# A change to a kernel

A Trainium2 kernel in Tile. Each change is traced through the code before it is run; then its result is given, and at the end why.

## The inputs

From the reference program:

~~~python
D_MODEL = 1024
BATCH = 1
SEQ = 1024
DEPTH = 1
MEM_LEN = 256
N_BRANCH = 4
BRANCH_WIDTH = D_MODEL // 4
RW_HEADS = 4
RW_HEAD_DIM = BRANCH_WIDTH // RW_HEADS
RW_DECAY_RANK = 64
RW_AAA_RANK = 64
RW_GATE_RANK = 160
RW_LN_EPS = 64e-5
RW_SHIFT_COLS = 3 * BRANCH_WIDTH + RW_DECAY_RANK + RW_AAA_RANK + RW_GATE_RANK
CONV_CH = BRANCH_WIDTH
CONV_WIDTH = 31
GLA_HEADS = 4
GLA_DK = BRANCH_WIDTH // 2 // GLA_HEADS
GLA_DV = BRANCH_WIDTH // GLA_HEADS
GLA_GATE_RANK = 16
GLA_TAU = 16.0
GLA_CHUNK = 64
GLA_EPS = 1e-5
FOX_HEADS = 4
FOX_HEAD_DIM = BRANCH_WIDTH // FOX_HEADS
FOX_BLOCK = 128
XA_HEADS = 4
XA_HEAD_DIM = D_MODEL // XA_HEADS
D_FF = ((8 * D_MODEL + 3 * 256 - 1) // (3 * 256)) * 256
ALPHA = (2.0 * DEPTH) ** 0.25
BETA = (8.0 * DEPTH) ** -0.25
LN_EPS = 1e-5
D_IN = sum(COL_SIZES)
kernel_name = "hybrid_rwkv7_conv_gla_fox_deepnorm"
_first_inputs = setup_inputs
_narrow_inputs = setup_inputs
~~~

The reference program's inputs, by name, type and shape:

~~~text
x: float32 [1, 1024, 1024]
mem: float32 [1, 256, 1024]
w_in: float32 [1, 1024, 7220]
rw_mu: float32 [1, 1056]
rw_w0: float32 [1, 256]
rw_w2: float32 [1, 64, 256]
rw_a0: float32 [1, 256]
rw_a2: float32 [1, 64, 256]
rw_g2: float32 [1, 160, 256]
rw_kk: float32 [1, 256]
rw_ka: float32 [1, 256]
rw_rk: float32 [1, 4, 64]
rw_ln_g: float32 [1, 256]
rw_ln_b: float32 [1, 256]
rw_up: float32 [1, 256, 1024]
cv_w: float32 [1, 31, 256]
cv_b: float32 [1, 256]
cv_ln_g: float32 [1, 256]
cv_ln_b: float32 [1, 256]
cv_up: float32 [1, 256, 1024]
gla_a2: float32 [1, 16, 128]
gla_ab: float32 [1, 128]
gla_ln_g: float32 [1, 256]
gla_up: float32 [1, 256, 1024]
fox_bf: float32 [1, 4]
fox_up: float32 [1, 256, 1024]
gate_b: float32 [1, 4, 1024]
w_out: float32 [1, 1024, 1024]
xa_wq: float32 [1, 1024, 1024]
xa_wk: float32 [1, 1024, 1024]
xa_wv: float32 [1, 1024, 1024]
xa_wo: float32 [1, 1024, 1024]
ffn_w1: float32 [1, 1024, 2816]
ffn_w3: float32 [1, 1024, 2816]
ffn_w2: float32 [1, 2816, 1024]
ln_g: float32 [1, 3, 1024]
ln_b: float32 [1, 3, 1024]
~~~

## The kernel

This version passes the check below. Parts that the changes do not touch are left out, as marked.

~~~python
import itertools
import math
from contextlib import ExitStack
import numpy as np
import concourse.bass as bass
import concourse.tile as tile
from concourse import mybir
from concourse._compat import with_exitstack
F32 = mybir.dt.float32
F32R = mybir.dt.float32r
BF16 = mybir.dt.bfloat16
U32 = mybir.dt.uint32
# ... lines 13 to 17 left out
DRAM = bass.MemoryType.DRAM
P = 128
T = 1024
D = 1024
KD = D // P
TH = 512
MEM = 256
NFF = 2816 // P
ALPHA = 2.0 ** 0.25
# ... lines 27 to 50 left out
def _consts():
# ... lines 52 to 54 left out
    def put(name, a):
        c[:, CC[name]:CC[name] + a.shape[1]] = a
# ... lines 57 to 76 left out
def hybrid_kernel(ctx, tc, io, out):
    nc = tc.nc
    mm = nc.tensor.matmul
    tt = nc.vector.tensor_tensor
    stt = nc.vector.scalar_tensor_tensor
# ... lines 82 to 84 left out
    wp = ctx.enter_context(tc.tile_pool(name="wp", bufs=2))
    pA = ctx.enter_context(tc.tile_pool(name="pA", bufs=16))
    pB = ctx.enter_context(tc.tile_pool(name="pB", bufs=9))
    pM = ctx.enter_context(tc.tile_pool(name="pM", bufs=8))
    stg = ctx.enter_context(tc.tile_pool(name="stg", bufs=3))
    cq_stack = ExitStack()
    cq = cq_stack.enter_context(tc.tile_pool(name="cq", bufs=1))
    dp = ctx.enter_context(tc.tile_pool(name="dp", bufs=1, space=DRAM))
    psg = ctx.enter_context(tc.tile_pool(name="psg", bufs=2, space=PSUM))
    bank = [0]
    def gps(name, shape=(P, TH), both=True):
        bank[0] = 1 - bank[0] if both else 0
        return psg.tile(list(shape), F32, tag=("g", "g2")[bank[0]], name=name)
# ... lines 98 to 111 left out
    def pc(name, i=0):
        return par[:, PC[name] + i:PC[name] + i + 1]
    ident = C("ident")
    hcol = C("bones")[:, 0::64]
    def load_consts():
# ... lines 117 to 125 left out
        nc.sync.dma_start(lv, io["levels"])
# ... lines 127 to 129 left out
        nc.sync.dma_start(cf, io["consts"][:, CC["ce"]:])
        nc.scalar.copy(ce, cf)
    def split(hi, lo, src, eng=nc.vector):
        nc.scalar.copy(hi, src)
        eng.tensor_tensor(out=lo, in0=src, in1=hi.bitcast(F32), op=ALU.subtract)
    def weight(src, pool=wp, th="whi", tl="wlo", eng=nc.vector, rp=wp, tr="raw"):
        raw = rp.tile([P, D], F32, tag=tr, name="wraw")
        nc.sync.dma_start(raw, src)
        hi = pool.tile([P, D], F32R, tag=th, name="whi")
        lo = pool.tile([P, D], F32R, tag=tl, name="wlo")
        split(hi, lo, raw, eng)
        return hi, lo
    def mm3(ps, pairs, start=True, stop=True, lag=99):
        n = len(pairs)
        for i in range(n + min(lag, n)):
            if i < n:
                mm(ps, lhsT=pairs[i][0], rhs=pairs[i][2], start=start and i == 0, stop=False)
            if i >= min(lag, n):
                lh, ll, rh, rl = pairs[i - min(lag, n)]
                mm(ps, lhsT=ll, rhs=rh, start=False, stop=False)
                latest[0] = mm(ps, lhsT=lh, rhs=rl, start=False, stop=stop and i == n + min(lag, n) - 1)
        return latest[0]
    latest = [None]
    def queued():
        return tc.issue_after(latest[0].ins)
    def drain(gen, n=None):
        while n is None or n > 0:
# ... lines 157 to 162 stand in the diff
        res = []
        for g in gens:
            next(g)
        yield
        for g in gens:
            drain(collect(g, res))
        return res
    def weave(fill, streams, n=1, idle=0, gate=None):
        live = [[g, None] for g in streams]
        while live or idle > 0:
            if not live:
                idle -= 1
            drain(fill, n)
            left = []
            for g in live:
                if g[1] is None or gate() >= g[1]:
                    with queued():
                        g[1] = next(g[0], g)
                if g[1] is not g:
                    left.append(g)
            live = left
    def run(gen):
        while True:
            try:
                next(gen)
            except StopIteration as e:
                return e.value
    def rstd(srcs, col, alloc, op, const, minus=(), order=ExitStack):
# ... lines 191 to 193 left out
        with order():
# ... lines 195 to 207 left out
        tt(out=e, in0=r, in1=r, op=ALU.mult)
        tt(out=e, in0=e, in1=v, op=ALU.mult)
        tsc(out=e, in0=e, scalar1=-0.5, scalar2=1.5, op0=ALU.mult, op1=ALU.add)
        tt(out=r, in0=r, in1=e, op=ALU.mult)
# ... lines 212 to 220 left out
    def hs(hf):
        return slice(hf * TH, (hf + 1) * TH)
    warm = stg.tile([P, TH], F32, tag="stg", name="warm")
    nc.vector.memset(warm, 0.0)
    ps = gps("ps_warm")
    for _ in range(3):
        mm(ps, lhsT=warm[:, 0:P], rhs=warm, start=True, stop=True)
    w_first = weight(io["wblk"][0])
    nc.sync.dma_start(par, io["params"])
    xraw = [pM.tile([P, T], F32, tag="M", name="xraw") for _ in range(KD)]
    xh = [pA.tile([P, T], F32R, tag="A", name="xh") for _ in range(KD)]
    xl = [pA.tile([P, T], F32R, tag="A", name="xl") for _ in range(KD)]
    for hf in range(2):
# ... lines 234 to 238 left out
    def project(src, evac, w=None, pieces=1, both=True):
        wh, wl = w or weight(src)
        for hf in range(2):
# ... lines 242 to 250 left out
    rkv = {n: [pB.tile([P, 2, TH], F32, tag="B", name=f"{n}{hf}") for hf in range(2)] for n in "rkv"}
    lo_in = {n: pB.tile([P, T], F32, tag="B", name=n) for n in ("xwa", "xg", "misc")}
# ... lines 253 to 262 left out
        tt(out=d0[:, 1:TH], in0=raw[:, 0:TH - 1], in1=raw[:, 1:TH], op=ALU.subtract)
        tt(out=d1, in0=raw[:, TH - 1:T - 1], in1=raw[:, TH:T], op=ALU.subtract)
        stt(out=d0, in0=d0, scalar=pc("mu", bi), in1=raw[:, 0:TH], op0=ALU.mult, op1=ALU.add)
        stt(out=d1, in0=d1, scalar=pc("mu", bi), in1=raw[:, TH:T], op0=ALU.mult, op1=ALU.add)
# ... lines 267 to 271 left out
    HK = KD // 2
    class Sevens:
        def __init__(self, ring, maker):
            self.ring, self.maker, self.made, self.used = ring, maker(self), [], 0
        def piece(self, src):
            pool, tag = self.ring[len(self.made) % len(self.ring)]
            t = pool.tile([P, 2, TH], F32R, tag=tag, name="piece")
            split(t[:, 0], t[:, 1], src)
            return t
        def top_up(self, n=99):
            while n > 0 and len(self.made) - self.used < len(self.ring):
                t = next(self.maker, None)
                if t is None:
                    return
                self.made.append(t)
                n -= 1
        def product(self, rh, alloc):
            self.top_up()
            ps = alloc()
            w, (h, l) = self.made[self.used], rh
            mm3(ps, [(w[:, 0, k * P:(k + 1) * P], w[:, 1, k * P:(k + 1) * P], h[k], l[k]) for k in range(HK)])
            self.used += 1
            return ps
        def seven(self, rhs, alloc, term, done):
            u, v = term()
            nc.scalar.copy(u, self.product(rhs[0], alloc))
            done(0, 0, u, self.product(rhs[1], alloc))
            tt(out=u, in0=u, in1=self.product(rhs[2], alloc), op=ALU.add)
            tt(out=v, in0=u, in1=self.product(rhs[3], alloc), op=ALU.add)
            ps = self.product(rhs[4], alloc)
            tt(out=u, in0=u, in1=ps, op=ALU.add)
            done(1, 1, v, ps)
            done(1, 0, u, self.product(rhs[5], alloc))
            done(0, 1, v, self.product(rhs[6], alloc))
    def comb(a, b, op):
        t = stg.tile([P, TH], F32, tag="stg", name="wcomb")
        nc.gpsimd.tensor_tensor(out=t, in0=a, in1=b, op=op)
        return t
    def sums(raws):
        a11, a21, a22 = raws[0][:, 0:TH], raws[1][:, 0:TH], raws[1][:, TH:]
        s1 = comb(a21, a22, ALU.add)
        s2 = comb(s1, a11, ALU.subtract)
        return s1, s2, comb(a11, a21, ALU.subtract)
    def plain(bi, w=None, between=None):
        raw = pM.tile([P, T], F32, tag="M", name="praw")
        g = project(io["wblk"][bi], lambda hf, ps: nc.scalar.copy(raw[:, hs(hf)], ps), w)
        drain(g, 1)
        if between:
            between()
        drain(g)
        shift(bi, raw)
    with ExitStack() as es:
        xtp = es.enter_context(tc.tile_pool(name="xtp", bufs=12))
        pairs0 = list(range(4, 8, 2)) + list(range(9, 9 + len(ST_BLOCKS), 2))
        def rows(u):
            pool, tag = (pM, "M") if u % 2 else (wp, "raw")
            raws = []
            for i in range(2):
                raws.append(pool.tile([P, D], F32, tag=tag, name="wraw"))
                nc.sync.dma_start(raws[i], io["wblk"][pairs0[u] + i])
            return raws
        def making(sv):
            nxt, ss = rows(0), None
# ... lines 335 to 378 left out
            t = pM.tile([P, 2, TH], F32, tag="M", name="term")
# ... lines 380 to 383 left out
            raws = [pM.tile([P, T], F32, tag="M", name="praw") for _ in range(2)]
            def done(i, l, a, ps):
                tt(out=raws[i][:, hs(l)], in0=a, in1=ps, op=ALU.add)
# ... lines 387 to 391 left out
            def done(i, l, a, ps):
                n = BLOCKS[b + i]
                t = pM.tile([P, TH], F32, tag="M", name="stg2")
                tt(out=t, in0=a, in1=ps, op=ALU.add)
                if n[0] == "c":
                    if n[1] == "b":
                        act(t, t, AF.Sigmoid)
                    held.setdefault(l, []).append(t)
                    if len(held[l]) < 2:
                        return
                    tt(out=t, in0=t, in1=held[l][0], op=ALU.mult)
                    n = "cu" + n[2]
                elif n[:2] == "fq":
                    act(t, t, AF.Copy, scale=0.125)
                nc.sync.dma_start(st_d[n][:, hs(l)], t)
            sv.seven(rhs0, bank0, term, done)
        for k in range(HK):
            t = pM.tile([P, TH], F32, tag="M", name="x12")
# ... lines 410 to 412 left out
    def rwkv(t1, ps1, fill):
# ... lines 414 to 419 left out
        AT = [t1.tile([P, 4, P], F32, tag=f"AT{c}", name=f"AT{c}") for c in range(4)]
# ... lines 421 to 447 left out
        def prepare(hf):
# ... lines 449 to 454 left out
            a, kk, sq = (pM.tile([P, 2, TH], F32, tag="M", name=n) for n in ("a", "kk", "sq"))
# ... lines 456 to 486 left out
            G = pM.tile([P, 4, 256], F32, tag="M", name="G")
# ... lines 488 to 525 left out
            y = pM.tile([P, 2, TH], F32, tag="M", name="y")
# ... lines 527 to 669 left out
            sq = pM.tile([P, 2, TH], F32, tag="M", name="ysq")
# ... lines 671 to 691 left out
        res = []
# ... lines 693 to 697 left out
        drain(fill)
# ... lines 699 to 709 left out
        s2 = es.enter_context(tc.tile_pool(name="s2", bufs=4))
# ... lines 711 to 715 left out
        act(tmp, tmp, AF.Exp, scale=-1.0)
        act(tmp, tmp, AF.Ln, bias=1.0)
        stt(out=dst, in0=x, scalar=0.0, in1=tmp, op0=ALU.min, op1=ALU.subtract)
# ... lines 719 to 721 left out
        def load(n):
            t = pB.tile([P, T], F32, tag="B", name=n)
            nc.sync.dma_start(t, st_d[n])
            return t
        gz = pB.tile([P, T], F32, tag="B", name="gz")
# ... lines 727 to 731 left out
                t = pB.tile([P, 2, TH], F32, tag="B", name="gin")
# ... lines 733 to 736 left out
        first = inputs(0)
        la = pB.tile([P, 8, P], F32, tag="B", name="la")
# ... lines 739 to 746 left out
        ke = pB.tile([P, T], F32, tag="B", name="ke")
        o = [pB.tile([P, T], F32, tag="B", name=f"go{b}") for b in range(2)]
        scm = []
        for _ in range(2):
            t = pB.tile([P, 2, 4, P], F32, tag="B", name="scm")
# ... lines 752 to 756 left out
        for hf in range(2):
# ... lines 758 to 859 left out
        fz = pB.tile([4, T], F32, tag="B", name="fz")
        nc.sync.dma_start(fz, fz_d)
        tsc(out=fz, in0=fz, scalar1=par[0:4, PC["foxb"]:PC["foxb"] + 1], scalar2=None, op0=ALU.add)
        tmp = pB.tile([4, T], F32, tag="B", name="fztmp")
# ... lines 864 to 892 left out
                    t = t2.tile([66, T], F32, tag="T", name=n)
# ... lines 894 to 896 left out
                    th = pB.tile([66, T], F32R, tag="B", name=n + "h")
# ... lines 898 to 900 left out
            vt = pB.tile([P, T], F32, tag="B", name="fvt")
            nc.sync.dma_start(vt, st_d[f"fv{p}"])
            vr = pB.tile([P, 8, P], F32, tag="B", name="fvr")
# ... lines 904 to 935 left out
        pr = pB.tile([P, T], F32, tag="B", name="fp")
# ... lines 937 to 943 left out
        pt = pB.tile([P, 8, P], F32, tag="B", name="fpt")
# ... lines 945 to 968 left out
    def conv(ps2):
        ys = []
        for b in range(2):
            u = pB.tile([P, T], F32, tag="B", name="cu")
            nc.sync.dma_start(u, st_d[f"cu{b}"])
            y = pB.tile([P, T], F32, tag="B", name="cy")
# ... lines 975 to 981 left out
        for hf in range(2):
# ... lines 983 to 986 left out
            sq = []
# ... lines 988 to 1002 left out
    class HL:
        def __init__(self, pool, tag, name, n=KD):
            self.h, self.l = [], []
            for lst in (self.h, self.l):
                for _ in range(n // 2):
                    t = pool.tile([P, 2, TH], F32R, tag=tag, name=name)
                    lst += [t[:, 0], t[:, 1]]
# ... lines 1010 to 1021 left out
    def up_weights(br, j, t2):
        raw = t2.tile([P, 256], F32, tag="uraw", name="uraw")
# ... lines 1024 to 1031 left out
    def first_branch(t2):
        y = values(0, t2)
        for j in range(KD):
            u = up_weights(0, j, t2)
            gh, gl = weight(io["wblk"][len(BLOCKS) + j])
            merged.append(pM.tile([P, T], F32, tag="M", name="merged"))
# ... lines 1038 to 1050 left out
    def other_branches(t2):
        for br in (1, 2, 3):
# ... lines 1053 to 1056 left out
            def ahead(n):
                while len(sgs) < min(n, len(todo)):
                    j, hf = todo[len(sgs)]
                    late = 3 in ready
                    t = (pB if late else t2).tile([P, TH], F32, tag="B" if late else "sg", name="gsig",
                                                  bufs=9 if late else 3)
# ... lines 1063 to 1076 left out
    def merge(t2):
        yield from first_branch(t2)
        others = other_branches(t2)
        for j in range(KD):
            yield from gate_block(16 + j, stg, "stg")
            for _ in range(10 if 3 in ready else 4):
                if next(others, None) is None:
                    break
                yield
        while True:
            r = next(others, others)
            if r is others:
# ... lines 1089 to 1091 left out
    with ExitStack() as es:
        ty = es.enter_context(tc.tile_pool(name="ty", bufs=2))
        ps2 = es.enter_context(tc.tile_pool(name="ps2", bufs=2, space=PSUM))
# ... lines 1095 to 1099 left out
        with tc.tile_pool(name="t2", bufs=1) as t2:
            cv = conv(ps2)
            next(cv)
            weave(pieces, [gla(t2, ps2), cv])
        with tc.tile_pool(name="t3", bufs=4) as t3:
            c_d = []
            weave(pieces, [collect(fox_decay(t3, ps2), c_d)])
            weave(pieces, [fox(t3, ps2, c_d[0])], FOX_PIECES)
        drain(pieces)
    cq_stack.close()
    t4 = ctx.enter_context(tc.tile_pool(name="t4", bufs=12))
    ps4 = ctx.enter_context(tc.tile_pool(name="ps4", bufs=4, space=PSUM))
    def proj_pairs(wh, wl, hl):
        return [(wh[:, k * P:(k + 1) * P], wl[:, k * P:(k + 1) * P], hl.h[k], hl.l[k]) for k in range(KD)]
# ... lines 1114 to 1125 stand in the diff
                self.eng.tensor_tensor(out=self.s, in0=a, in1=self.ap[j], op=ALU.add)
        def square(self, j, c, first):
            ap = self.ap[j]
            tt(out=ap, in0=ap, in1=c, op=ALU.subtract)
            t = self.tmp()[:, 0:self.w]
            act(t, ap, AF.Square)
            if first:
                self.acc = t
# ... lines 1134 to 1140 stand in the diff
                act(dst, ap, AF.Identity, scale=g, bias=b)
            else:
                nc.gpsimd.tensor_scalar(out=dst, in0=ap, scalar1=g, scalar2=b, op0=ALU.mult, op1=ALU.add)
        def steps(self, sink):
            q = self.alloc("ps_mean")[:, 0:self.w]
            with queued():
                mm(q, lhsT=C("ones1k"), rhs=self.s, start=True, stop=True)
            yield
            for j in range(KD):
                self.square(j, q, j == 0)
                yield
# ... lines 1152 to 1158 stand in the diff
            w, H = self.w, KD // 4
            if j < H:
                super().add(j)
            if j == H - 1:
                self.c = self.alloc("ps_mean")[:, 0:w]
                mm(self.c, lhsT=C("ones256"), rhs=self.s, start=True, stop=True)
                for i in range(H):
                    self.square(i, self.c, i == 0)
# ... lines 1167 to 1173 stand in the diff
        def finish(self, dst):
            last, acc = KD - 1, self.acc
            t = cp.tile([P, 1], F32, tag="warm", name="warm")
            act(t, acc[:, 0:1], AF.Sqrt)
            self.square(last, self.c, True)
            ds = (self.s1, self.ap[last])
            m = self.alloc("ps_mean")[:, 0:self.w]
            for i, d in enumerate(ds):
                mm(m, lhsT=C("ones1k"), rhs=d, start=i == 0, stop=i == 1)
            def centre(js):
                for j in js:
                    tt(out=self.ap[j], in0=self.ap[j], in1=m, op=ALU.subtract)
            root = rstd((acc, self.acc), C("ones1k", 1), self.alloc, ALU.add, LN_EPS, minus=ds)
            centre(range(KD - 2))
            res = []
            root = collect(root, res)
            next(root)
            centre(range(KD - 2, KD))
# ... lines 1192 to 1201 stand in the diff
        stt(out=dst, in0=xr, scalar=ALPHA, in1=ps, op0=ALU.mult, op1=ALU.add)
    mh += [HL(pB, "B", "mA"), HL(t4, "T", "mB")]
    for hf in range(2):
        for j in range(KD):
            split(mh[hf].h[j], mh[hf].l[j], merged[j][:, hs(hf)])
    x1 = [pM.tile([P, T], F32, tag="M", name="x1") for _ in range(KD)]
    x1_d = dp.tile([KD, P, T], F32, tag="x1_d", name="x1_d")
    xq = [HL(pB, "B", "x1A"), HL(t4, "T", "x1B")]
    def sink1(hf):
        def f(j, ap):
            nc.sync.dma_start(x1_d[j, :, hs(hf)], ap)
            split(xq[hf].h[j], xq[hf].l[j], ap)
# ... lines 1214 to 1216 left out
    def memory():
        mth, mtl = [], []
        for g in range(2):
            raw = wp.tile([P, 4, MEM], F32, tag="raw", name="mraw")
            nc.sync.dma_start(raw, io["memT"][4 * g:4 * g + 4].rearrange("k p m -> p k m"))
            h = pA.tile([P, 4, MEM], F32R, tag="A", name="memh")
            l = pA.tile([P, 4, MEM], F32R, tag="A", name="meml")
            split(h, l, raw)
            mth += [h[:, k] for k in range(4)]
            mtl += [l[:, k] for k in range(4)]
        def load(n):
            h, g = units[n]
            kw = dict(pool=pA, th="A", tl="A", rp=t4, tr="T") if n > 6 and n % 2 else {}
            if g < 2:
                return weight(io["xa_wk"][2 * h + g], **kw)
            return weight(io["xa_wv"][2 * h + g - 2], eng=nc.vector if g == 2 else nc.gpsimd, **kw)
        units = [(h, g) for h in range(4) for g in range(4)]
        ws = [load(0)]
        for n, (h, g) in enumerate(units):
# ... lines 1236 to 1239 left out
                    th_, tl_ = (pA.tile([P, 4, MEM], F32R, tag="A", name=n_) for n_ in ("kTh", "kTl"))
# ... lines 1241 to 1246 left out
            else:
                if h == 0 and g == 2:
                    for lst, n_ in ((vhi, "vh"), (vlo, "vl")):
                        lst.extend(pA.tile([P, D], F32R, tag="A", name=n_) for _ in range(2))
                if g == 2:
                    ps = gps("ps_v", (P, 2, MEM))
                for m in range(2):
                    ms = slice(m * P, (m + 1) * P)
                    for i in range(4):
                        k, cs = 4 * (g - 2) + i, slice(i * MEM, (i + 1) * MEM)
# ... lines 1257 to 1260 left out
                if g == 3:
                    cs = slice(h * MEM, (h + 1) * MEM)
# ... lines 1263 to 1268 left out
    side, mem = iter(()), memory()
    for hf in range(2):
        ln = Norm(x1, hs(hf), 0, sps)
        for j in range(KD):
# ... lines 1273 to 1278 left out
            drain(side, 3)
            if hf == 1 and j >= 2:
                drain(mem, 1)
        drain(side)
        side = ln.steps(sink1(hf))
    for n in (2, 2, 2, 2, 1, 1, 2, 2, 2, 2):
        drain(mem, 1)
        drain(side, n)
    drain(side)
    qh = [HL(pA, "A", "qA"), HL(pM, "M", "qB")]
    probs = t4.tile([P, 2, MEM], F32, tag="xp", name="xp", bufs=1)
    def attend(hf, h):
        def scores(i):
            ps = sps("ps_xs", (P, MEM))
            ts_ = slice(i * P, (i + 1) * P)
# ... lines 1294 to 1311 left out
        pth = t4.tile([P, 2, TH], F32R, tag="T", name="pth")
        ptl = t4.tile([P, 2, TH], F32R, tag="T", name="ptl")
# ... lines 1314 to 1316 left out
        with tc.issue_after(ins):
            for d in range(2):
                ps = sps("ps_xo")
                cs = slice((2 * h + d) * P, (2 * h + d + 1) * P)
# ... lines 1321 to 1324 left out
        for ps, pairs, _ in items:
            yield mm3(ps, pairs[0:4], True, False)
        for ps, pairs, evac in items:
# ... lines 1328 to 1330 left out
    def queries():
# ... lines 1332 to 1337 left out
        ws = [weight(io["xa_wq"][j]) for j in (KD - 2, KD - 1)]
        for hf in range(2):
            yield from gemms([item(ws[0], KD - 2, hf)])
            yield from gemms([item(ws[1], KD - 1, hf)])
    x2 = [pB.tile([P, T], F32, tag="B", name="x2") for _ in range(KD)]
    ln2 = []
    def outputs(hf):
        ws = []
# ... lines 1346 to 1350 left out
        for js in ((0, 1), (2,), (3,), (4,), (5,), (6,), (7,)):
# ... lines 1352 to 1356 left out
        for _ in range(n):
# ... lines 1358 to 1383 left out
    def diff(a, b):
        t = stg.tile([P, TH], F32, tag="stg", name="xdiff")
        nc.gpsimd.tensor_tensor(out=t, in0=a, in1=b, op=ALU.subtract)
        return t
    def sink2(hf):
        def f(j, ap):
            split(xf[hf].h[j], xf[hf].l[j], ap)
        return f
    def sums_of_x():
        xt.extend((HL(pA, "A", "xT12"), HL(t4, "T", "xT3", KD // 2)))
        for k in range(KD // 2):
            j = k + KD // 2
            b11, b12, b22 = x2[k][:, hs(0)], x2[k][:, hs(1)], x2[j][:, hs(1)]
            t1 = diff(b12, b11)
            split(xt[0].h[k], xt[0].l[k], t1)
            yield
            t2 = diff(b22, t1)
            split(xt[0].h[j], xt[0].l[j], t2)
            yield
            t3 = diff(b22, b12)
            split(xt[1].h[k], xt[1].l[k], t3)
            yield
    def ffn_weights(f, eng=nc.vector, **kw):
        return [weight(io[n][f], eng=eng, **kw) for n in ("ffn_w1", "ffn_w3")]
    early = dict(pool=pA, th="A", tl="A", rp=t4, tr="T")
    w13 = []
    side = ln2[0].steps(sink2(0))
    og = outputs(1)
    for _ in range(8):
        fill(og, 2)
        drain(side, 3)
        if len(w13) == 0 and _ == 6:
# ... lines 1416 to 1426 stand in the diff
            p.append(gps("ps_lead"))
            mm3(p[-1], proj_pairs(*w, xf[hf]))
            drain(side, m)
# ... lines 1430 to 1438 stand in the diff
        pool, tag = place or RING[len(made) % len(RING)]
        t = pool.tile([P, 2, TH], F32R, tag=tag, name="piece")
# ... lines 1441 to 1497 stand in the diff
            t = next(maker, None)
            if t is None:
# ... lines 1500 to 1525 stand in the diff
        used[0] += 1
# ... lines 1527 to 1565 stand in the diff
        drain(lead_up(f, 0, w13[f], ((1, 4), (4, 1), (1, 4), (4, 0))[f]))
        if f == 0:
            w13.append(ffn_weights(2, nc.gpsimd))
        if f == 1:
            w13.append(ffn_weights(3, nc.gpsimd, pool=pM, th="M", tl="M"))
    drain(side)
    side = sums_of_x()
    for f in reversed(range(LEAD)):
        g = lead_up(f, 1, w13[f] if f > 1 else ffn_weights(f), (2, 2))
        if f == 0:
            top_up(1)
            next(g)
            top_up(2)
        drain(g)
    drain(side)
    xt4 = HL(pA, "A", "xT4", HK)
    for k in range(HK):
# ... lines 1583 to 1604 stand in the diff
            tt(out=ps, in0=a, in1=ps, op=ALU.add)
# ... lines 1606 to 1677 stand in the diff
    o = {}
    off = {}
    n = 0
    for name, size in (("r", 256), ("k", 256), ("v", 256), ("xw", 64), ("xa", 64), ("xg", 160),
                       ("ca", 256), ("cb", 256), ("gq", 128), ("gk", 128), ("gv", 256), ("gr", 256),
                       ("gz", 16), ("fq", 256), ("fk", 256), ("fv", 256), ("fz", 4), ("gate", 4096)):
# ... lines 1684 to 1687 left out
    z = lambda m: np.zeros((D, m), w.dtype)
    blocks = []
    for b in BLOCKS:
        if b == "xwa":
            blocks.append(cols("xw", 0, 128))
        elif b == "xg":
            blocks.append(cols("xg", 0, 128))
        elif b == "misc":
            blocks.append(np.concatenate([cols("xg", 128, 32), cols("gz", 0, 16), z(16),
                                          cols("fz", 0, 4), z(60)], 1))
        elif b in ("gq", "gk"):
            blocks.append(cols(b))
        else:
            blocks.append(cols(b[:-1], int(b[-1]) * P))
    blocks += [cols("gate", j * P) for j in range(32)]
    def tiles(m):
        K, F = m.shape
        return m.reshape(K // P, P, F // P, P).transpose(2, 1, 0, 3).reshape(F // P, P, K)
    o["wblk"] = tiles(np.concatenate(blocks, 1))
    o["xT"] = f["x"][0].T.reshape(KD, P, T)
    o["memT"] = f["mem"][0].T.reshape(KD, P, MEM)
    for n in ("w_out", "xa_wq", "xa_wk", "xa_wo", "ffn_w1", "ffn_w3"):
# ... lines 1710 to 1715 left out
    def put(name, a):
        a = a.reshape(-1, P).T
        prm[:, PC[name]:PC[name] + a.shape[1]] = a
# ... lines 1719 to 1735 left out
def _build(arrays):
    import concourse.bacc as bacc
    nc = bacc.Bacc("TRN2", target_bir_lowering=False, num_devices=1, dynamic_dma_scratch_size=2048)
    io = {n: nc.dram_tensor(n, a.shape, mybir.dt.from_np(a.dtype), kind="ExternalInput").ap()
# ... lines 1740 to 1751 left out
~~~

## The check

Each version is built for the chip and then run in the instruction-level simulator with its race detector on. The run must end, and the outputs must be finite and agree with the reference within bounds. A version can fail by a data race, a semaphore race, a deadlock, NaN or inf, wrong values, a read of memory that it has not written, or a refusal by the build. The simulator fills memory that was never written with NaN and refuses most reads of bytes that still belong to an earlier tile. Tile gives a tile its slot at its first write; tiles of one tag take their slots in the order in which the code first writes them, while other ready work may be reordered; a deadlock over slots is found when the kernel is built. The race detector takes semaphore waits and drains, with what follows from them, as order. Queue order serves between TensorE's matmuls and transposes, except in the row-tile case below; on another engine it does not order a compute instruction's write after an earlier compute instruction's read, whatever the distance. It also counts as data races, when nothing orders them, two engines on one PSUM bank and 32-partition quadrant, reads included; two matmuls from different row tiles of one tiling mode into one bank and quadrant; and two Pool instructions in which different Q7 cores both read or both write the same 16 partitions, the cores being counted from each operand's start partition. A wait on an engine's compute instruction covers its earlier compute instructions. Most reads of SBUF or PSUM bytes last written under another tensor's name are refused, padding included.

## Change 1, to the kernel above

~~~diff
--- before.py
+++ after.py
@@ -157,6 +157,10 @@
             if next(gen, gen) is gen:
                 return
             n = n if n is None else n - 1
+    def collect_all(gen, res):
+        for x in gen:
+            res.append(x)
+            yield
     def collect(gen, res):
         res.append((yield from gen))
     def both(gens):
@@ -1114,12 +1118,13 @@
     def sps(name, shape=(P, TH)):
         return ps4.tile(list(shape), F32, tag="s", name=name)
     class Norm:
-        def __init__(self, tiles, sl, idx, alloc, eng=nc.vector, sq=None, tmp=None):
-            self.ap = [t[:, sl] for t in tiles]
+        def __init__(self, tiles, sl, idx, alloc, eng=nc.vector, sq=None, tmp=None, order=range(KD), room=None):
+            self.ap, self.order = [tiles[j][:, sl] for j in order], order
             self.w = sl.stop - sl.start
             self.idx, self.alloc, self.eng, self.sq = idx, alloc, eng, sq or eng
             self.tmp = tmp or (lambda: stg.tile([P, TH], F32, tag="stg", name="lnq"))
-            self.s = t4.tile([P, TH], F32, tag="lns", name="lns", bufs=1)[:, 0:self.w]
+            self.room = room or (lambda: t4.tile([P, TH], F32, tag="lns", name="lns", bufs=1))
+            self.s = self.room()[:, 0:self.w]
         def add(self, j):
             if j:
                 a = self.ap[0] if j == 1 else self.s
@@ -1134,7 +1139,8 @@
             else:
                 (self.sq if j < KD // 2 else self.eng).tensor_tensor(out=self.acc, in0=self.acc, in1=t, op=ALU.add)
         def affine(self, j, rs, dst=None, on_act=False):
-            ap, g, b = self.ap[j], pc("lng", 8 * self.idx + j), pc("lnb", 8 * self.idx + j)
+            n = 8 * self.idx + self.order[j]
+            ap, g, b = self.ap[j], pc("lng", n), pc("lnb", n)
             dst = ap if dst is None else dst
             tt(out=ap, in0=ap, in1=rs, op=ALU.mult)
             if on_act:
@@ -1152,7 +1158,7 @@
             rs = yield from rstd([self.acc], C("ones1k", 1), self.alloc, ALU.add, LN_EPS, order=queued)
             for j in range(KD):
                 self.affine(j, rs)
-                sink(j, self.ap[j])
+                sink(self.order[j], self.ap[j])
                 yield
     class LastNorm(Norm):
         def add(self, j):
@@ -1167,7 +1173,7 @@
             if j >= H and j < KD - 1:
                 self.square(j, self.c, False)
                 if j == H + 1:
-                    self.s1 = t4.tile([P, TH], F32, tag="lns", name="lns", bufs=1)[:, 0:w]
+                    self.s1 = self.room()[:, 0:w]
                 if j > H:
                     a = self.ap[H] if j == H + 1 else self.s1
                     self.eng.tensor_tensor(out=self.s1, in0=a, in1=self.ap[j], op=ALU.add)
@@ -1192,10 +1198,11 @@
             drain(root)
             rs = res[0]
             for j in range(0, KD, 2):
-                o = t4.tile([P, 2, TH], F32, tag="T", name="lno")[:, :, 0:self.w]
+                o = pM.tile([P, 2, TH], F32, tag="M", name="lno")[:, :, 0:self.w]
                 for i in range(2):
                     self.affine(j + i, rs, o[:, i], i == 1)
-                nc.sync.dma_start(dst[j:j + 2].rearrange("j p t -> p j t"), o)
+                n = self.order[j]
+                nc.sync.dma_start(dst[n:n + 2].rearrange("j p t -> p j t"), o)
     def residual(dst, src, ps):
         xr = t4.tile([P, TH], F32, tag="xr", name="xr", bufs=2)
         nc.sync.dma_start(xr, src)
@@ -1416,11 +1423,66 @@
             w13.append(ffn_weights(0, **early))
     fill(og, 1)
     drain(side)
+    LEAD, NP = 4, NFF // 2
     hid = {}
-    LEAD = 4
-    def hid_tile(f, hf, pool=pM, tag="M"):
-        hid[f, hf] = pool.tile([P, 2, TH], F32R, tag=tag, name="hid")
-        return hid[f, hf]
+    hid_d = [[dp.tile([2, P, TH], F32, tag=f"hid_d{i}_{m}", name=f"hid_d{i}_{m}") for m in range((NP + 1) // 2)]
+             for i in range(7)]
+    sum_d = [[dp.tile([2, P, D], F32, tag=f"sum_d{i}_{m}", name=f"sum_d{i}_{m}") for m in range((NP + 1) // 2)]
+             for i in range(2)]
+    def hid_half(f, hf):
+        if f not in hid:
+            hid[f] = pM.tile([P, 2, TH], F32, tag="M", name="hid")
+        return hid[f][:, hf]
+    def hidden_sums(n):
+        a, b = hid.pop(2 * n), hid.pop(2 * n + 1)
+        sub = nc.gpsimd.tensor_tensor
+        t = pM.tile([P, 2, TH], F32, tag="M", name="hsum")
+        u = pM.tile([P, 2, TH], F32, tag="M", name="hsum")
+        b11, b12, b21, b22 = a[:, 0], a[:, 1], b[:, 0], b[:, 1]
+        def put(i, ap):
+            nc.sync.dma_start(hid_d[i][n // 2][n % 2], ap)
+        put(0, b11)
+        put(1, b21)
+        sub(out=t[:, 0], in0=b12, in1=b11, op=ALU.subtract)
+        put(3, t[:, 0])
+        put(6, b22)
+        yield
+        sub(out=t[:, 1], in0=b22, in1=t[:, 0], op=ALU.subtract)
+        put(2, t[:, 1])
+        yield
+        sub(out=u[:, 0], in0=b22, in1=b12, op=ALU.subtract)
+        put(4, u[:, 0])
+        yield
+        sub(out=u[:, 1], in0=b21, in1=t[:, 1], op=ALU.subtract)
+        put(5, u[:, 1])
+        yield
+    def weight_sums():
+        for n in range(NP):
+            e, o = (pM.tile([P, D], F32, tag="M", name="w2raw") for _ in range(2))
+            for i, t in enumerate((e, o)):
+                nc.sync.dma_start(t, io["ffn_w2"][2 * n + i])
+            yield
+            yield
+            a11, a21, a12, a22 = e[:, 0:TH], e[:, TH:], o[:, 0:TH], o[:, TH:]
+            for x, y, z, op in ((a22, a21, a22, ALU.add), (a21, a11, a21, ALU.subtract),
+                                (a11, a22, a11, ALU.subtract), (a12, a12, a11, ALU.subtract)):
+                nc.gpsimd.tensor_tensor(out=x, in0=y, in1=z, op=op)
+                if x is a11:
+                    nc.sync.dma_start(sum_d[0][n // 2][n % 2], e)
+                yield
+            nc.sync.dma_start(sum_d[1][n // 2][n % 2], o)
+    ready_sums = []
+    def sums_aside():
+        ws, turn = weight_sums(), 0
+        while True:
+            if ready_sums:
+                yield from hidden_sums(ready_sums.pop(0))
+                continue
+            turn += 1
+            if turn % 2:
+                next(ws, None)
+            yield
+    aside = sums_aside()
     def lead_up(f, hf, ws, steps=(0, 0)):
         p = []
         for w, m in zip(ws, steps):
@@ -1430,9 +1492,7 @@
             yield
         s = t4.tile([P, TH], F32, tag="xp", name="hs", bufs=1)
         act(s, p[0], AF.Silu)
-        tt(out=s, in0=s, in1=p[1], op=ALU.mult)
-        t = hid_tile(f, hf)
-        split(t[:, 0], t[:, 1], s)
+        tt(out=hid_half(f, hf), in0=s, in1=p[1], op=ALU.mult)
     RING = ((pB, "B"), (wp, "whi"), (wp, "wlo"), (wp, "whi"), (wp, "wlo"))
     made, used = [], [0]
     def piece(src, place=None, eng=nc.vector):
@@ -1441,57 +1501,29 @@
         split(t[:, 0], t[:, 1], src, eng)
         return t
     def rows(n, u):
-        pool, tag = (pM, "M") if u > 1 and u % 2 == 0 else (wp, "raw")
+        pool, tag = (pM, "M") if u % 2 else (wp, "raw")
         raws = []
         for i in range(2):
             raws.append(pool.tile([P, D], F32, tag=tag, name="wraw"))
             nc.sync.dma_start(raws[i], io[n[0]][n[1] + i])
         return raws
     pairs_f = list(range(LEAD, NFF, 2))
-    units = [("ffn_w2", f) for f in reversed(range(0, LEAD, 2))]
-    for f in pairs_f:
-        units.append(("ffn_w1", f))
-        if LEAD < f < NFF - 2:
-            units.append(("ffn_w2", f - 2))
-        units.append(("ffn_w3", f))
+    units = [(w, f) for f in pairs_f for w in ("ffn_w1", "ffn_w3")]
     def making():
         nxt, ss = rows(units[0], 0), None
-        for u, (n, f) in enumerate(units):
+        for u in range(len(units)):
             raws = nxt
             more = u + 1 < len(units)
-            if n == "ffn_w2":
-                for i in range(4):
-                    yield piece(raws[i % 2][:, i // 2 * TH:i // 2 * TH + TH])
-                    if i == (3 if u < 2 else 0):
-                        nxt = rows(units[u + 1], u + 1)
-                if ss is None and units[u + 1][0] != "ffn_w2":
-                    ss = sums(nxt)
-                continue
-            s1, s2, s3 = ss
             a = [r[:, i * TH:(i + 1) * TH] for r in raws for i in range(2)]
-            if f == NFF - 2:
-                late.append(a)
-                for src in (a[0], a[1], s2, s3, a[3]):
-                    yield piece(src)
-                    if src is a[0] and more:
-                        nxt = rows(units[u + 1], u + 1)
-                ss = sums(nxt) if more else None
-                continue
+            s1, s2, s3 = ss or sums(raws)
             yield piece(a[0])
             if more:
                 nxt = rows(units[u + 1], u + 1)
             for src in (a[1], s2, s1, s3, a[3]):
                 yield piece(src)
-            s4 = comb(a[1], s2, ALU.subtract)
-            t = piece(s4)
-            ss = sums(nxt) if more and units[u + 1][0] != "ffn_w2" else None
+            t = piece(comb(a[1], s2, ALU.subtract))
+            ss = sums(nxt) if more else None
             yield t
-        for a in late:
-            s1 = comb(a[2], a[3], ALU.add)
-            yield piece(s1)
-            s2 = comb(s1, a[0], ALU.subtract)
-            yield piece(comb(a[1], s2, ALU.subtract))
-    late = []
     maker = making()
     def top_up(n=99):
         while n > 0 and len(made) - used[0] < len(RING):
@@ -1500,26 +1532,9 @@
                 return
             made.append(t)
             n -= 1
-    def down(f, hfs, first=False):
-        for jh in range(2):
-            top_up(1)
-            w = made[used[0]:used[0] + 2]
-            for j in range(HK):
-                cs = slice(j * P, (j + 1) * P)
-                for hf in hfs:
-                    ps = gps("ps_w2")
-                    mm3(ps, [(w[i][:, 0, cs], w[i][:, 1, cs], hid[f + i, hf][:, 0], hid[f + i, hf][:, 1])
-                             for i in range(2)])
-                    xs = x2[HK * jh + j][:, hs(hf)]
-                    if first:
-                        stt(out=xs, in0=xs, scalar=ALPHA, in1=ps, op0=ALU.mult, op1=ALU.add)
-                    else:
-                        tt(out=xs, in0=xs, in1=ps, op=ALU.add)
-                if j < HK - 1:
-                    top_up(1)
-            used[0] += 2
     def product(rh, alloc):
         top_up()
+        drain(aside, 1)
         ps = alloc()
         w, (h, l) = made[used[0]], rh
         mm3(ps, [(w[:, 0, k * P:(k + 1) * P], w[:, 1, k * P:(k + 1) * P], h[k], l[k]) for k in range(HK)])
@@ -1527,39 +1542,25 @@
         return ps
     def term():
         return t4.tile([P, TH], F32, tag="xr", name="term", bufs=2)
-    def seven(alloc, done):
+    def seven(alloc, done, hook=None):
+        ps = []
+        def nxt():
+            i = len(ps)
+            if hook:
+                hook(i)
+            ps.append(product(rhs[i], alloc))
+            return ps[i]
         u = term()
-        nc.scalar.copy(u, product(rhs[0], alloc))
-        done(0, 0, u, product(rhs[1], alloc))
-        tt(out=u, in0=u, in1=product(rhs[2], alloc), op=ALU.add)
+        nc.scalar.copy(u, nxt())
+        done(0, 0, u, nxt())
+        tt(out=u, in0=u, in1=nxt(), op=ALU.add)
         v = term()
-        tt(out=v, in0=u, in1=product(rhs[3], alloc), op=ALU.add)
-        ps = product(rhs[4], alloc)
-        tt(out=u, in0=u, in1=ps, op=ALU.add)
-        done(1, 1, v, ps)
-        done(1, 0, u, product(rhs[5], alloc))
-        done(0, 1, v, product(rhs[6], alloc))
-    def five(alloc, done, terms, after=(None, None)):
-        u, v = terms[0](), None
-        nc.scalar.copy(u, product(rhs[0], alloc))
-        done(0, 0, u, product(rhs[1], alloc))
-        tt(out=u, in0=u, in1=product(rhs[2], alloc), op=ALU.add)
-        if after[0]:
-            after[0]()
-        v = terms[1]()
-        tt(out=v, in0=u, in1=product(rhs[4], alloc), op=ALU.add)
-        if after[1]:
-            after[1]()
-        done(1, 0, v, product(rhs[5], alloc))
-        return u, v
-    def two(alloc, done, u, v):
-        ps = product(rhs[3], alloc)
-        tt(out=u, in0=u, in1=ps, op=ALU.add)
-        done(1, 1, v, ps)
-        drain(side, 2)
-        done(0, 1, u, product(rhs[6], alloc))
-        drain(side, 2)
-    halves = (hs(0), hs(1))
+        tt(out=v, in0=u, in1=nxt(), op=ALU.add)
+        q = nxt()
+        tt(out=u, in0=u, in1=q, op=ALU.add)
+        done(1, 1, v, q)
+        done(1, 0, u, nxt())
+        done(0, 1, v, nxt())
     side = ln2[1].steps(sink2(1))
     w13.append(ffn_weights(1, nc.gpsimd, **early))
     for f in range(LEAD):
@@ -1583,22 +1584,11 @@
         t = diff(x2[k + HK][:, hs(0)], xt[0].h[k + HK].bitcast(F32))
         nc.gpsimd.tensor_tensor(out=t, in0=t, in1=xt[0].l[k + HK].bitcast(F32), op=ALU.subtract)
         split(xt4.h[k], xt4.l[k], t)
-    for f in reversed(range(0, LEAD, 2)):
-        down(f, (0, 1), f == LEAD - 2)
+    ready_sums.extend(range(LEAD // 2))
     def quarter(x, i):
         return x.h[HK * i:HK * i + HK], x.l[HK * i:HK * i + HK]
     rhs = (quarter(xf[0], 0), quarter(xf[0], 1), quarter(xt[0], 1), quarter(xt[0], 0), quarter(xt[1], 0),
            quarter(xt4, 0), quarter(xf[1], 1))
-    w2p = {}
-    def resident(fs, place, eng):
-        raws = {}
-        for f in fs:
-            raws[f] = t4.tile([P, D], F32, tag="T", name="wraw")
-            nc.sync.dma_start(raws[f], io["ffn_w2"][f])
-        for i in range(2):
-            for f in fs:
-                w2p[f, i] = piece(raws[f][:, i * TH:(i + 1) * TH], place, eng)
-                yield
     gate = {}
     def gate_of(f):
         def done(i, l, a, ps):
@@ -1606,72 +1596,182 @@
             act(ps, ps, AF.Silu)
             gate[f, i, l] = ps
         return done
-    def hidden(f, place=()):
+    def hidden(f):
         def done(i, l, a, ps):
             x = t4.tile([P, TH], F32, tag="xp", name="hs", bufs=1)
             tt(out=x, in0=a, in1=ps, op=ALU.add)
-            tt(out=x, in0=x, in1=gate[f, i, l], op=ALU.mult)
-            t = hid_tile(f + i, l, *place)
-            split(t[:, 0], t[:, 1], x)
+            tt(out=hid_half(f + i, l), in0=x, in1=gate[f, i, l], op=ALU.mult)
         return done
     def bank_s():
         return sps("ps_w1")
     def bank_g():
         return gps("ps_w3")
+    ORDER = (0, 1, 2, 4, 5, 3)
+    w2v = io["ffn_w2"].rearrange("(n i) p c -> n i p c", i=2)
+    c0, c1 = slice(0, TH), slice(TH, D)
+    def count(m):
+        return min(2, NP - 2 * m)
+    def weights_of(p, m):
+        n = count(m)
+        i, c = {0: (0, c0), 1: (1, c0), 5: (1, c1)}.get(p, (None, None))
+        if i is None:
+            i, c = {2: (0, c0), 4: (0, c1), 6: (1, c0), 3: (1, c1)}[p]
+            src = sum_d[i][m][0:n, :, c]
+        else:
+            src = w2v[2 * m:2 * m + n, i, :, c]
+        return src.rearrange("n p c -> p n c")
+    def load(src, n, pool, tag, w=TH):
+        t = pool.tile([P, 2, TH], F32, tag=tag, name="draw")[:, 0:n, 0:w]
+        nc.sync.dma_start(t, src)
+        return t
+    loads = [(p, m) for p in ORDER for m in range((NP + 1) // 2)]
+    fetched = []
+    def fetch(n):
+        while len(fetched) < min(n, len(loads)):
+            p, m = loads[len(fetched)]
+            place = (t4, "T") if len(fetched) < 2 else (pA, "A")
+            fetched.append((load(weights_of(p, m), count(m), *place),
+                            load(hid_d[p][m][0:count(m)].rearrange("n p t -> p n t"), count(m), *place)))
+    RING_W = ((wp, "whi"), (wp, "wlo"), (wp, "whi"), (wp, "wlo"), (pB, "B"))
+    RING_R = ((pM, "M"), (pM, "M"), (pM, "M"), (pA, "A"), (pA, "A"))
+    steps_d = [(p, n) for p in ORDER for n in range(NP)]
+    made_d, used_d = [], [0]
+    def make_d(n):
+        while n > 0 and len(made_d) < len(steps_d) and len(made_d) - used_d[0] < len(RING_W):
+            p, k = steps_d[len(made_d)]
+            i = ORDER.index(p) * ((NP + 1) // 2) + k // 2
+            fetch(i + 4)
+            w, r = (t[:, k % 2] for t in fetched[i])
+            r_lo = nc.gpsimd if p == 3 else nc.vector
+            made_d.append((piece(w, RING_W[len(made_d) % 5]), piece(r, RING_R[len(made_d) % 5], r_lo)))
+            n -= 1
+    w_last = []
+    def last_weights():
+        for m in range((NP + 1) // 2):
+            t = load(weights_of(6, m), count(m), wp, "raw")
+            yield
+            for n in range(count(m)):
+                w_last.append(piece(t[:, n], (t4, "T")))
+                yield
+    def banks():
+        return [a("ps_d") for a in (gps, sps, gps, sps)]
+    def block_product(p, each=lambda: None):
+        ps = banks()
+        for n in range(NP):
+            make_d(99)
+            w, r = made_d[used_d[0]]
+            for j in range(HK):
+                cs = slice(j * P, (j + 1) * P)
+                mm3(ps[j], [(w[:, 0, cs], w[:, 1, cs], r[:, 0], r[:, 1])], n == 0, n == NP - 1)
+            used_d[0] += 1
+            each()
+        return ps
+    def before_down(i):
+        if i == 2:
+            fetch(2)
+        elif i > 3:
+            make_d(1)
     LAST = NFF - 2
-    for f in pairs_f[:-1]:
+    for f in pairs_f:
         seven(bank_s, gate_of(f))
-        if f > LEAD:
-            down(f - 2, (0,) if f == LAST - 2 else (0, 1))
-        seven(bank_g, hidden(f))
-    uv1 = five(bank_s, gate_of(LAST), (term, term))
-    t3 = []
-    def term3():
-        if not t3:
-            t = t4.tile([P, 2, TH], F32, tag="T", name="term")
-            t3.extend((t[:, 0], t[:, 1]))
-        return t3.pop(0)
-    uv3 = five(bank_g, hidden(LAST, (t4, "T")), (term3, lambda: t3.pop(0)),
-               (lambda: drain(resident((LAST - 2, LAST - 1), (pA, "A"), nc.gpsimd)),
-                lambda: drain(resident((LAST, LAST + 1), (t4, "T"), nc.vector))))
+        seven(bank_g, hidden(f), before_down if f == LAST else None)
+        ready_sums.append(f // 2)
     def sink3(sl):
         def f(j, ap):
             nc.sync.dma_start(out[j, :, sl], ap)
         return f
-    side = iter(())
     def tmp():
-        return t4.tile([P, TH], F32, tag="T", name="lnq")
-    for n, sl in enumerate((slice(0, 512), slice(512, 768), slice(768, 1024))):
-        hf, w = sl.start // TH, sl.stop - sl.start
-        ts_ = slice(sl.start - hf * TH, sl.stop - hf * TH)
-        if n == 1:
-            two(bank_s, gate_of(LAST), *uv1)
-            two(bank_g, hidden(LAST, (t4, "T")), *uv3)
-        fs = list(range(NFF - (4 if n == 0 else 6), NFF))
-        ln = Norm(x2, sl, 2, gps, sq=nc.gpsimd, tmp=tmp) if n < 2 else LastNorm(x2, sl, 2, gps, tmp=tmp)
-        def mms(ps, j, fs, start, stop):
-            cs = slice(j % HK * P, (j % HK + 1) * P)
-            mm3(ps, [(w2p[f, j // HK][:, 0, cs], w2p[f, j // HK][:, 1, cs],
-                      hid[f, hf][:, 0, ts_], hid[f, hf][:, 1, ts_]) for f in fs], start, stop)
-        ahead = 3 if n < 2 else 1
-        for js in (range(ahead), *((j,) for j in range(ahead, KD))):
-            ps = [(sps if j != 2 else gps)("ps_w2")[:, 0:w] for j in js]
-            if len(js) > 1:
-                for j, p in zip(js, ps):
-                    mms(p, j, fs[:-2], True, False)
-            for j, p in zip(js, ps):
-                mms(p, j, fs[-2:] if len(js) > 1 else fs, len(js) == 1, True)
-                tt(out=x2[j][:, sl], in0=x2[j][:, sl], in1=p, op=ALU.add)
-                ln.add(j)
-                drain(side, 2 if n == 1 else 3)
-            if n == 0:
-                if js[0] == 0:
-                    rest = resident((LAST - 4, LAST - 3), (pA, "A"), nc.vector)
-                drain(rest, 1)
-        drain(side)
-        if n < 2:
-            side = ln.steps(sink3(sl))
-    ln.finish(out[:, :, sl])
+        return pA.tile([P, TH], F32, tag="A", name="lnq")
+    def four(name):
+        ts = [pA.tile([P, 2, TH], F32, tag="A", name=name) for _ in range(2)]
+        return [t[:, i] for t in ts for i in range(2)]
+    def scaled(js, sl, add):
+        for j, a in zip(js, add):
+            x = x2[j][:, sl]
+            stt(out=x, in0=x, scalar=ALPHA, in1=a, op0=ALU.mult, op1=ALU.add)
+    def added(js, sl, ps):
+        for j, q in zip(js, ps):
+            x = x2[j][:, sl]
+            tt(out=x, in0=x, in1=q, op=ALU.add)
+    lows, highs = range(HK), range(HK, KD)
+    u = four("du")
+    for a, q in zip(u, block_product(0, lambda: drain(aside, 1))):
+        nc.scalar.copy(a, q)
+    scaled(lows, hs(0), u)
+    ln = Norm(x2, hs(0), 2, gps, sq=nc.gpsimd, tmp=tmp)
+    early_w = last_weights()
+    turns = [0]
+    def make_last():
+        turns[0] += 1
+        if turns[0] % 2:
+            drain(early_w, 1)
+    added(lows, hs(0), block_product(1, make_last))
+    for j in lows:
+        ln.add(j)
+    for a, q in zip(u, block_product(2, make_last)):
+        tt(out=a, in0=a, in1=q, op=ALU.add)
+    v = four("dv")
+    for a, b, q in zip(v, u, block_product(4, make_last)):
+        tt(out=a, in0=b, in1=q, op=ALU.add)
+    scaled(highs, hs(0), v)
+    scaled(highs, hs(1), v)
+    added(highs, hs(0), block_product(5, make_last))
+    drain(early_w)
+    for j in highs:
+        ln.add(j)
+    side = ln.steps(sink3(hs(0)))
+    ps = block_product(3, lambda: drain(side, 1))
+    added(highs, hs(1), ps)
+    for a, q in zip(u, ps):
+        tt(out=a, in0=a, in1=q, op=ALU.add)
+    scaled(lows, hs(1), u)
+    W = TH // 2
+    sls = [slice(TH + i * W, TH + (i + 1) * W) for i in range(2)]
+    place = tuple(highs) + tuple(lows)
+    def last_pieces(i):
+        for m in range((NP + 1) // 2):
+            n = count(m)
+            t = load(hid_d[6][m][0:n, :, i * W:(i + 1) * W].rearrange("n p t -> p n t"), n, wp, "raw", W)
+            r = pA.tile([P, 2, 2, W], F32R, tag="A", name="piece")
+            split(r[:, 0, 0:n], r[:, 1, 0:n], t, nc.gpsimd)
+            yield from ((r[:, 0, k], r[:, 1, k]) for k in range(n))
+    ps = [sps("ps_d", (P, 2, W)) for _ in range(2)]
+    ln = Norm(x2, sls[0], 2, gps, sq=nc.gpsimd, tmp=tmp, order=place)
+    rest = last_pieces(1)
+    rs_b = []
+    for n, (rh, rl) in enumerate(last_pieces(0)):
+        for j in lows:
+            cs = slice(j * P, (j + 1) * P)
+            w = w_last[n]
+            for i, (a, b) in enumerate(((w[:, 0, cs], rh), (w[:, 1, cs], rh), (w[:, 0, cs], rl))):
+                latest[0] = mm(ps[j // 2][:, j % 2], lhsT=a, rhs=b, start=n == i == 0 and j % 2 == 0,
+                               stop=n == NP - 1 and i == 2 and j % 2 == 1)
+        drain(side, 1)
+        if n < HK:
+            ln.add(n)
+        else:
+            drain(collect_all(rest, rs_b), 2)
+    drain(side)
+    drain(collect_all(rest, rs_b))
+    for j in lows:
+        added((j,), sls[0], (ps[j // 2][:, j % 2],))
+        ln.add(HK + j)
+    side = ln.steps(sink3(sls[0]))
+    lnb = LastNorm(x2, sls[1], 2, gps, tmp=tmp, order=place, room=tmp)
+    for j in highs:
+        lnb.add(j - HK)
+    for j in lows:
+        cs = slice(j * P, (j + 1) * P)
+        q = sps("ps_d")[:, 0:W]
+        half = [(w_last[n][:, 0, cs], w_last[n][:, 1, cs], *rs_b[n]) for n in range(NP)]
+        mm3(q, half[0:NP // 2], True, False)
+        drain(side, 3)
+        mm3(q, half[NP // 2:], False, True)
+        added((j,), sls[1], (q,))
+        lnb.add(HK + j)
+        drain(side, 3)
+    drain(side)
+    lnb.finish(out[:, :, sls[1]])
 def _pack(inp):
     f = {k: np.asarray(v) for k, v in inp.items()}
     w = f["w_in"][0]
~~~

### Trace

1. The hunks, in order.
- `collect_all` is a new generator helper.
- `Norm` gains `order` and `room`. `affine` and the sinks index by `order`.
- `LastNorm` takes `s1` from `room()`. `finish` puts `lno` in tag M and indexes `dst` by `order`.
- `hid_d` (7 x 6) and `sum_d` (2 x 6) are new DRAM tiles. `hidden_sums`, `weight_sums` and `sums_aside` are the new generators that fill them.
- `hid_half` makes hid a plain F32 tile in tag M.
- `rows`, `units` and `making` lose the ffn_w2 rows. `down` is gone.
- `product` gains `drain(aside, 1)`. `seven` gains `hook`. `five` and `two` go.
- The tail becomes seven block products over the hidden pairs, six of them fed by `fetch` and `make_d` (tags T, A, whi, wlo, B, M). Product 6 is spread over two quarter-width columns.

2. Algebra of the seven products. In `weight_sums` the in-place ops give a22 = a21+a22 (s1), a21 = a11-a21 (s3), a11 = s1-a11 (s2), a12 = a12-s2 (s4). So `sum_d[0]` holds [s2, s3] and `sum_d[1]` holds [s4, s1]. `weights_of` maps 2 to (0,c0)=s2, 4 to (0,c1)=s3, 6 to (1,c0)=s4 and 3 to (1,c1)=s1. This matches the order a0, a1, s2, s1, s3, a3, s4 in `making`. `hidden_sums` gives t1 = b12-b11 at 3, t2 = b22-t1 at 2, t3 = b22-b12 at 4 and b21-t2 at 5, the same places as `rhs`. The indices agree.

3. Operand legality. The Pool ops read and write SBUF tiles from partition 0, so each core keeps its own 16 partitions. DMA moves only SBUF and DRAM. `mm3(ps[j], ...)` fills a [P, TH] F32 bank of 512 columns, which the Trainium skill's PSUM page gives as the limit of one matmul.

4. Shared banks in the quarter stage. `ps[j // 2][:, j % 2]` puts two groups in one bank. The start flag is `n == i == 0 and j % 2 == 0`, so only the first matmul in the bank clears bits. The odd j finds its bits clear and overwrites on its own columns. The PSUM page of the Trainium skill names this idiom for disjoint columns, so the place closes.

5. Slots of tag M (8). At the third `product` there are hid 0 to 3 (4), `wraw` from an odd unit (2) and `hsum` (2), which makes 8. Pair 0 then drops two hid tiles. hid 4 and 5 come only at the end of the second seven, after the eight drains that finish pairs 0 and 1. Later there are hid 2, hsum 2, w2raw 2 and wraw 2, again 8. No cycle shows.

6. Who writes `sum_d` before it is read? The only writer is `weight_sums`, and its only caller is `next(ws, None)` inside `sums_aside`, under `if turn % 2`. `aside` is advanced in two printed places: `drain(aside, 1)` in `product`, and `block_product(0, lambda: drain(aside, 1))`. `drain` takes one step per count.

7. Steps available. `pairs_f = range(4, 22, 2)` has 9 entries. Each runs `seven` twice with 7 products, so 9 x 14 = 126 steps. `lead_up` calls `mm3` directly and adds none. `block_product(0, ...)` calls `each` once per n for NP = 11, so the total is 137.

8. Steps taken by `hidden_sums`. It has four yields, and `ready_sums` receives 0 and 1 and then f // 2 for nine pairs, 11 in all, costing 44 steps. The last pair is appended after the final seven, so its four steps fall within the 11 of block product 0. Resuming after a fourth yield continues into the next work in the same step, so no step is lost. 137 - 44 = 93 turns remain. Odd turns out of 93 are 47, so `next(ws, None)` runs 47 times.

9. Steps needed by `weight_sums`. Per n there are two bare yields and one after each of four ops, so 6. For n = 0, call 1 loads, call 2 idles, calls 3 and 4 do the first two ops, call 5 does a11 and stores `e`, call 6 does a12, and call 7 stores `o`. The store of `e` is at call 6n+5 and that of `o` at 6n+7. For the middle trip n = 5 these are 35 and 37, both reached. For n = 7 they are 47 and 49: `e` is stored at the last call, `o` is not. For n = 8, `e` needs call 53. For n = 10 the needs are 65 and 67.

10. Could a later caller make up the difference? Block products 1, 2, 4 and 5 pass `make_last`, which drains `early_w`. Product 3 drains `side`. No later printed line drains `aside`, and it is defined after the left-out portions of the attention code. So `sum_d[0][4]`, `sum_d[0][5]`, `sum_d[1][4]` and `sum_d[1][5]` get no write at all, and `sum_d[1][3]` lacks its second half.

11. Are those bytes read? For p = 2, `fetch` runs over all m of 0 to 5, and `weights_of(2, 4)` returns `sum_d[0][4][0:2, :, c0]`. That DMA loads rows for n = 8 and 9, never written, and m = 5 likewise for n = 10. p = 4, p = 3 and `last_weights` (p = 6) do the same. The failure depends on Python counts alone, so every schedule meets it. `hid_d`, by contrast, is complete, since its 44 steps come first.

12. Remaining places, briefly. `scaled(highs, hs(1), v)` precedes `added(highs, hs(1), ps)`, and lows of hs(1) are scaled from `u` after product 3. `order=place` gives highs first, and `finish` indexes pairs 4,5 / 6,7 / 0,1 / 2,3, all contiguous. These close.

13. Weighing. The algebra, bank sharing and tag M counts close. The background generator gets 47 of the 67 calls it needs, so block product 2 reads DRAM that nothing wrote. Certain on any schedule, the forecast is a refused read of unwritten memory, with NaN only as its consequence.

Verdict before the run: it reads memory that it has not written, or goes out of bounds (chance of passing: 4 in 100).

### Result

The version produced NaN or inf.

~~~text
NonfiniteError: hid_d0_5_11996 has 65536 nan elements, 100%
~~~

## Trying a fix

The message names `hid_d[0][5]`: 65536 elements are its one row in use, 128 x 512, all NaN. Pair 10 joins `ready_sums` after the final `seven`, and `put(0, b11)` runs only when `aside` next advances, in `each()`. But `before_down` has made three steps, and the first `make_d(99)` of block product 0 makes k = 3 and 4. For k = 4, i = 2, so `fetch(i + 4)` traces load 5, the row's read, before its write. Step 11 wrongly calls `hid_d` complete. The same slip stands at `sum_d`: step 9's 47 calls against 67. A repair must store pair 10 before block product 0 and finish `weight_sums` beforehand; ungating its turns gives 86 calls without growing its two tag M tiles.

~~~diff
--- before.py
+++ after.py
@@ -1474,12 +1474,10 @@
     ready_sums = []
     def sums_aside():
-        ws, turn = weight_sums(), 0
+        ws = weight_sums()
         while True:
             if ready_sums:
                 yield from hidden_sums(ready_sums.pop(0))
                 continue
-            turn += 1
-            if turn % 2:
-                next(ws, None)
+            next(ws, None)
             yield
     aside = sums_aside()
@@ -1695,4 +1693,5 @@
             tt(out=x, in0=x, in1=q, op=ALU.add)
     lows, highs = range(HK), range(HK, KD)
+    drain(aside, 4)
     u = four("du")
     for a, q in zip(u, block_product(0, lambda: drain(aside, 1))):
~~~

The four steps before `u` store all of pair 10 before load 5 is traced. The 126 product steps less 40 for pairs 0 to 9 leave 86 turns, so the 67 calls end inside the sevens. Tag M then holds three pieces, two hid and two `hsum` tiles, 7 of 8; the earlier peak stays 8. A later fault in the tail, which the NaN stopped the run from reaching, is the main remaining risk. Chance of passing: 77 in 100.

The patched version passed the check.

The pass confirms that the two mends together suffice; it proves neither alone, and the patched version was not run on a chip. The patch cures the order fault and the shortage of calls. "The same slip" is loose: `sum_d` lacked calls, and the 47 are counted in step 8, not in step 9. The "must" of the try is too strict: `weight_sums` could have gone on through block product 0, since the first load from `sum_d` is traced in block product 1. One drained step would already have stored the row in question; four give up the interleaving of pair 10 with block product 0, whose `lambda: drain(aside, 1)` now finds nothing to do. The half-rate pacing of `weight_sums` goes too.

## Why change 1 failed

The deciding rule is one of trace order: a load traced before its producing store gets no data from it. Before the change, `down` read hid tiles in SBUF and the weights came from `io["ffn_w2"]`, so no prefetch could pass a store. For `sum_d` the rule is a count: a generator stores only what its calls reach. By the code, a chip would also load whatever DRAM held (not run).

The trace in hindsight. The forecast was right that the kernel loads DRAM it has not written, but it named a refused read where the run reported NaN, and its cause, `sum_d`, is not the reported one. The miss is step 11: "`hid_d`, by contrast, is complete, since its 44 steps come first" is false. Step 8 had the place, the 11 steps of block product 0, but did not compare it with the fetch that runs ahead of them.

Step 5's "only at the end of the second seven" is false: hid 4 is first written after that seven's second product, at drain 9.

The `sum_d` shortage recounts: 137 - 44 = 93 turns, 47 calls against 67.

To carry over. When a background generator stores blocks that a prefetch later loads, compare for every block, and for the last one first, the code position of its store with that of its earliest load, counting how far the prefetch runs ahead, besides checking the total number of steps.
